# Input transposition and normalisation at the start of the heads phase: PSUM bank rotation, the source of the VectorE scaling, and the place of the first weight split

A Trainium2 kernel in raw Bass, reviewed for correctness before it was run.

## The reference

~~~python
import math, functools
import jax, jax.numpy as jnp
from jax import lax
import numpy as np
D_MODEL = 2048
BATCH = 1
SEQ = 256
DEPTH = 1
DEC_BATCH = 8
DEC_SEQ = 4
PAST_LEN = 1024
PAGE_SIZE = 128
A_HEADS = 8
A_DQK = 128
A_DV = 256
A_QK_W = A_HEADS * A_DQK
A_V_W = A_HEADS * A_DV
A_CHUNK = 64
GATE_CAP = 15.0
B_HEADS = 16
B_Q_LORA = 512
B_KV_LORA = 512
B_NOPE = 128
B_ROPE = 64
B_QK = B_NOPE + B_ROPE
B_V = 128
ROPE_THETA = 10000.0
Q_BLOCK = 128
ATTN_SCALE = B_QK ** -0.5
D_FF = 5632
CONV_W = 3
EPS = 1e-6
IN_SPLITS = (A_QK_W, A_QK_W, A_V_W, A_V_W, A_HEADS, A_HEADS, B_Q_LORA, B_KV_LORA, B_ROPE, D_MODEL, D_MODEL)
D_IN = sum(IN_SPLITS)
kernel_name = 'hybrid_mlstm_mla_convffn_step'
def rmsnorm(x, g):
    x32 = x.astype(jnp.float32)
    r = lax.rsqrt(jnp.mean(x32 * x32, axis=-1, keepdims=True) + EPS)
    return (x32 * r * g.astype(jnp.float32)).astype(x.dtype)
def soft_cap(x):
    return GATE_CAP * jnp.tanh(x / GATE_CAP)
def rope(x, pos):
    half = x.shape[-1] // 2
    freqs = ROPE_THETA ** (-jnp.arange(half, dtype=jnp.float32) / half)
    ang = pos.astype(jnp.float32)[..., None] * freqs
    cos = jnp.cos(ang).astype(x.dtype)
    sin = jnp.sin(ang).astype(x.dtype)
    x1, x2 = x[..., :half], x[..., half:]
    return jnp.concatenate([x1 * cos - x2 * sin, x2 * cos + x1 * sin], axis=-1)
def qk_norm(x_nope, x_rope, g_nope, g_rope):
    x = jnp.concatenate([x_nope, x_rope], axis=-1)
    return rmsnorm(x, jnp.concatenate([g_nope, g_rope, g_rope]))
def split_cols(z):
    parts = []
    off = 0
    for w in IN_SPLITS:
        parts.append(z[..., off:off + w])
        off += w
    return parts
def project_in(x, pos, g_attn_norm, w_in, b_gates, g_q_a, w_uq, g_qk_nope_q, g_qk_rope_q, g_kv_a):
    b, s, _ = x.shape
    xn = rmsnorm(x, g_attn_norm)
    z = jnp.einsum('bsd,de->bse', xn, w_in)
    qa, ka, va, oa, ia, fa, cq, ckv, kr, gate_a, gate_b = split_cols(z)
    q_a = qa.reshape(b, s, A_HEADS, A_DQK)
    k_a = ka.reshape(b, s, A_HEADS, A_DQK) * (A_DQK ** -0.5)
    v_a = va.reshape(b, s, A_HEADS, A_DV)
    i_pre = ia + b_gates[:A_HEADS]
    f_pre = fa + b_gates[A_HEADS:]
    q_b = jnp.einsum('bsc,che->bshe', rmsnorm(cq, g_q_a), w_uq)
    q_b = qk_norm(q_b[..., :B_NOPE], rope(q_b[..., B_NOPE:], pos[:, None]), g_qk_nope_q, g_qk_rope_q)
    c_kv = rmsnorm(ckv, g_kv_a)
    k_rope = rope(kr, pos)
    return q_a, k_a, v_a, i_pre, f_pre, oa, q_b, c_kv, k_rope, gate_a, gate_b
def mlstm_chunkwise(q, k, v, log_i, log_f, C0, n0, m0, chunk):
    bsz, nh, s, _ = q.shape
    nc = s // chunk
    def chunks(t):
        return jnp.moveaxis(t.reshape(t.shape[:2] + (nc, chunk) + t.shape[3:]), 2, 0)
    causal = jnp.tril(jnp.ones((chunk, chunk), dtype=bool))
    def step(carry, xc):
        C, n, m = carry
        qc, kc, vc, li, lf = xc
        bcum = jnp.cumsum(lf, axis=-1)
        log_w = bcum[..., :, None] - bcum[..., None, :] + li[..., None, :]
        log_w = jnp.where(causal, log_w, -jnp.inf)
        log_state = bcum + m[..., None]
        m_row = jnp.maximum(log_state, jnp.max(log_w, axis=-1))
        w = jnp.exp(log_w - m_row[..., None])
        w_state = jnp.exp(log_state - m_row)
        sc = jnp.einsum('bhld,bhsd->bhls', qc, kc) * w
        num = jnp.einsum('bhls,bhsv->bhlv', sc, vc) + w_state[..., None] * jnp.einsum('bhld,bhdv->bhlv', qc, C)
        den = jnp.sum(sc, axis=-1) + w_state * jnp.einsum('bhld,bhd->bhl', qc, n)
        h = num / jnp.maximum(jnp.abs(den), jnp.exp(-m_row))[..., None]
        b_last = bcum[..., -1]
        log_k = b_last[..., None] - bcum + li
        m_new = jnp.maximum(b_last + m, jnp.max(log_k, axis=-1))
        wk = jnp.exp(log_k - m_new[..., None])
        decay = jnp.exp(b_last + m - m_new)
        kw = kc * wk[..., None]
        C_new = decay[..., None, None] * C + jnp.einsum('bhsd,bhsv->bhdv', kw, vc)
        n_new = decay[..., None] * n + jnp.sum(kw, axis=2)
        return (C_new, n_new, m_new), h
    (C, n, m), h = lax.scan(step, (C0, n0, m0), tuple(chunks(t) for t in (q, k, v, log_i, log_f)))
    h = jnp.moveaxis(h, 0, 2).reshape(bsz, nh, s, v.shape[-1])
    return h, C, n, m
def mlstm_branch(q, k, v, i_pre, f_pre, o_pre, C0, n0, m0, g_out):
    b, s, nh, _ = q.shape
    f32 = jnp.float32
    tr = lambda t: jnp.swapaxes(t, 1, 2).astype(f32)
    log_i = soft_cap(i_pre.astype(f32))
    log_f = jax.nn.log_sigmoid(soft_cap(f_pre.astype(f32)))
    hid, C, n, m = mlstm_chunkwise(tr(q), tr(k), tr(v), tr(log_i), tr(log_f),
                                   C0.astype(f32), n0.astype(f32), m0.astype(f32), math.gcd(s, A_CHUNK))
    hid = jnp.swapaxes(hid, 1, 2)
    hid = rmsnorm(hid, g_out.reshape(nh, A_DV)).reshape(b, s, nh * A_DV).astype(o_pre.dtype)
    return hid * jax.nn.sigmoid(o_pre), C, n, m
def mla_keys(c_kv, k_rope, w_uk, g_kn, g_kr):
    k_nope = jnp.einsum('...sc,chd->...shd', c_kv, w_uk)
    k_r = jnp.broadcast_to(k_rope[..., None, :], k_nope.shape[:-1] + (B_ROPE,))
    return qk_norm(k_nope, k_r, g_kn, g_kr)
def mla_attend(q, k, c_kv, mask, w_uv):
    s = jnp.einsum('bqhe,bkhe->bhqk', q, k).astype(jnp.float32) * ATTN_SCALE
    s = jnp.where(mask, s, -jnp.inf)
    p = jax.nn.softmax(s, axis=-1).astype(c_kv.dtype)
    o_lat = jnp.einsum('bhqk,bkc->bqhc', p, c_kv)
    return jnp.einsum('bqhc,chv->bqhv', o_lat, w_uv)
def mla_prompt(q, c_kv, k_rope, w_uk, w_uv, g_kn, g_kr):
    b, s = q.shape[:2]
    k = mla_keys(c_kv, k_rope, w_uk, g_kn, g_kr)
    qb = math.gcd(s, Q_BLOCK)
    k_pos = jnp.arange(s)
    def block(i):
        start = i * qb
        q_blk = lax.dynamic_slice_in_dim(q, start, qb, axis=1)
        mask = k_pos[None, :] <= (start + jnp.arange(qb))[:, None]
        return mla_attend(q_blk, k, c_kv, mask, w_uv)
    o = lax.map(block, jnp.arange(s // qb))
    return jnp.moveaxis(o, 0, 1).reshape(b, s, B_HEADS * B_V)
def mla_sample(q, c_kv_new, k_rope_new, cache_kv_latent, cache_k_rope, page_table, layer, w_uk, w_uv, g_kn, g_kr):
    bd, s = q.shape[:2]
    past = page_table.shape[1] * cache_kv_latent.shape[2]
    k_pos = jnp.arange(past + s)
    q_pos = past + jnp.arange(s)
    mask = k_pos[None, :] <= q_pos[:, None]
    def one(args):
        pt, q_seq, c_new, r_new = args
        lat = jnp.concatenate([cache_kv_latent[layer, pt].reshape(past, B_KV_LORA).astype(c_new.dtype), c_new], axis=0)
        kr = jnp.concatenate([cache_k_rope[layer, pt].reshape(past, B_ROPE).astype(r_new.dtype), r_new], axis=0)
        k = mla_keys(lat, kr, w_uk, g_kn, g_kr)
        return mla_attend(q_seq[None], k[None], lat[None], mask, w_uv)[0]
    o = lax.map(one, (page_table, q, c_kv_new, k_rope_new))
    return o.reshape(bd, s, B_HEADS * B_V)
def conv_ffn(x, prev, w_up, w_conv, b_conv, w_down):
    s = x.shape[1]
    u = jnp.einsum('bsd,df->bsf', x, w_up)
    ext = jnp.concatenate([prev.astype(u.dtype), u], axis=1)
    c = b_conv + sum(ext[:, j:j + s] * w_conv[j] for j in range(CONV_W))
    gate, val = c[..., :D_FF], c[..., D_FF:]
    out = jnp.einsum('bsf,fd->bsd', jax.nn.silu(gate) * val, w_down)
    return out, ext[:, ext.shape[1] - (CONV_W - 1):]
def layer(x, pos, C0, n0, m0, conv0, attend, g_attn_norm, w_in, b_gates, g_q_a, w_uq, g_qk_nope_q, g_qk_rope_q,
          g_kv_a, g_mlstm_out, w_branch_a, w_branch_b, w_out, g_ffn_norm, w_up, w_conv, b_conv, w_down):
    q_a, k_a, v_a, i_pre, f_pre, o_pre, q_b, c_kv, k_rope, gate_a, gate_b = project_in(
        x, pos, g_attn_norm, w_in, b_gates, g_q_a, w_uq, g_qk_nope_q, g_qk_rope_q, g_kv_a)
    h_a, C, n, m = mlstm_branch(q_a, k_a, v_a, i_pre, f_pre, o_pre, C0, n0, m0, g_mlstm_out)
    h_b = attend(q_b, c_kv, k_rope)
    merged = jax.nn.sigmoid(gate_a) * (h_a @ w_branch_a) + jax.nn.sigmoid(gate_b) * (h_b @ w_branch_b)
    x = x + merged @ w_out
    f, conv_new = conv_ffn(rmsnorm(x, g_ffn_norm), conv0, w_up, w_conv, b_conv, w_down)
    return x + f, (c_kv, k_rope, C, n, m, conv_new)
def setup_inputs(seed: int = 0) -> dict:
    key = jax.random.key(seed)
    ks = jax.random.split(key, 40)
    f32 = jnp.float32
    n_pages = PAST_LEN // PAGE_SIZE
    n_used = DEC_BATCH * n_pages
    n_pool = n_used + (n_used + 3) // 4
    nrm = lambda k, shape, s=1.0: s * jax.random.normal(k, shape, f32)
    gain = lambda k, shape: 1.0 + 0.05 * jax.random.normal(k, shape, f32)
    b_gates = jnp.concatenate([nrm(ks[10], (DEPTH, A_HEADS), 0.01), 3.0 + nrm(ks[11], (DEPTH, A_HEADS), 0.5)], axis=-1)
    page_table = jax.random.permutation(ks[9], n_pool)[:n_used].reshape(DEC_BATCH, n_pages).astype(jnp.int32)
    return {
        'x_prompt': nrm(ks[0], (BATCH, SEQ, D_MODEL)),
        'x_sample': nrm(ks[1], (DEC_BATCH, DEC_SEQ, D_MODEL)),
        'cache_kv_latent': nrm(ks[2], (DEPTH, n_pool, PAGE_SIZE, B_KV_LORA)),
        'cache_k_rope': nrm(ks[3], (DEPTH, n_pool, PAGE_SIZE, B_ROPE)),
        'state_mlstm_C': nrm(ks[4], (DEPTH, DEC_BATCH, A_HEADS, A_DQK, A_DV), 0.2),
        'state_mlstm_n': nrm(ks[5], (DEPTH, DEC_BATCH, A_HEADS, A_DQK), 0.2),
        'state_mlstm_m': jax.random.uniform(ks[6], (DEPTH, DEC_BATCH, A_HEADS), f32, 0.0, 3.0),
        'state_conv': nrm(ks[7], (DEPTH, DEC_BATCH, CONV_W - 1, 2 * D_FF)),
        'page_table': page_table,
        'g_attn_norm': gain(ks[12], (DEPTH, D_MODEL)),
        'w_in': nrm(ks[13], (DEPTH, D_MODEL, D_IN), D_MODEL ** -0.5),
        'b_gates': b_gates,
        'g_q_a': gain(ks[14], (DEPTH, B_Q_LORA)),
        'w_uq': nrm(ks[15], (DEPTH, B_Q_LORA, B_HEADS, B_QK), B_Q_LORA ** -0.5),
        'g_qk_nope_q': gain(ks[16], (DEPTH, B_NOPE)),
        'g_qk_rope_q': gain(ks[17], (DEPTH, B_ROPE // 2)),
        'g_kv_a': gain(ks[18], (DEPTH, B_KV_LORA)),
        'w_uk': nrm(ks[19], (DEPTH, B_KV_LORA, B_HEADS, B_NOPE), B_KV_LORA ** -0.5),
        'w_uv': nrm(ks[20], (DEPTH, B_KV_LORA, B_HEADS, B_V), B_KV_LORA ** -0.5),
        'g_qk_nope_k': gain(ks[21], (DEPTH, B_NOPE)),
        'g_qk_rope_k': gain(ks[22], (DEPTH, B_ROPE // 2)),
        'g_mlstm_out': gain(ks[23], (DEPTH, A_V_W)),
        'w_branch_a': nrm(ks[24], (DEPTH, A_V_W, D_MODEL), A_V_W ** -0.5),
        'w_branch_b': nrm(ks[25], (DEPTH, B_HEADS * B_V, D_MODEL), (B_HEADS * B_V) ** -0.5),
        'w_out': nrm(ks[26], (DEPTH, D_MODEL, D_MODEL), D_MODEL ** -0.5),
        'g_ffn_norm': gain(ks[27], (DEPTH, D_MODEL)),
        'w_up': nrm(ks[28], (DEPTH, D_MODEL, 2 * D_FF), D_MODEL ** -0.5),
        'w_conv': nrm(ks[29], (DEPTH, CONV_W, 2 * D_FF), CONV_W ** -0.5),
        'b_conv': nrm(ks[30], (DEPTH, 2 * D_FF), 0.01),
        'w_down': nrm(ks[31], (DEPTH, D_FF, D_MODEL), D_FF ** -0.5),
    }
def reference(x_prompt, x_sample, cache_kv_latent, cache_k_rope, state_mlstm_C, state_mlstm_n, state_mlstm_m,
              state_conv, page_table, g_attn_norm, w_in, b_gates, g_q_a, w_uq, g_qk_nope_q, g_qk_rope_q, g_kv_a,
              w_uk, w_uv, g_qk_nope_k, g_qk_rope_k, g_mlstm_out, w_branch_a, w_branch_b, w_out, g_ffn_norm,
              w_up, w_conv, b_conv, w_down):
    f32 = jnp.float32
    bp, s_p, _ = x_prompt.shape
    s_s = x_sample.shape[1]
    past = page_table.shape[1] * cache_kv_latent.shape[2]
    pos_p = jnp.arange(s_p, dtype=jnp.int32)
    pos_s = past + jnp.arange(s_s, dtype=jnp.int32)
    hp, hs = x_prompt, x_sample
    new_p, new_s = [], []
    for l in range(DEPTH):
        wl = (g_attn_norm[l], w_in[l], b_gates[l], g_q_a[l], w_uq[l], g_qk_nope_q[l], g_qk_rope_q[l], g_kv_a[l],
              g_mlstm_out[l], w_branch_a[l], w_branch_b[l], w_out[l], g_ffn_norm[l], w_up[l], w_conv[l], b_conv[l],
              w_down[l])
        attend_p = functools.partial(mla_prompt, w_uk=w_uk[l], w_uv=w_uv[l], g_kn=g_qk_nope_k[l], g_kr=g_qk_rope_k[l])
        attend_s = functools.partial(mla_sample, cache_kv_latent=cache_kv_latent, cache_k_rope=cache_k_rope,
                                     page_table=page_table, layer=l, w_uk=w_uk[l], w_uv=w_uv[l],
                                     g_kn=g_qk_nope_k[l], g_kr=g_qk_rope_k[l])
        C0 = jnp.zeros((bp, A_HEADS, A_DQK, A_DV), f32)
        n0 = jnp.zeros((bp, A_HEADS, A_DQK), f32)
        m0 = jnp.zeros((bp, A_HEADS), f32)
        conv0 = jnp.zeros((bp, CONV_W - 1, 2 * D_FF), x_prompt.dtype)
        hp, st_p = layer(hp, pos_p, C0, n0, m0, conv0, attend_p, *wl)
        hs, st_s = layer(hs, pos_s, state_mlstm_C[l], state_mlstm_n[l], state_mlstm_m[l], state_conv[l], attend_s, *wl)
        new_p.append(st_p)
        new_s.append(st_s)
    dts = (cache_kv_latent.dtype, cache_k_rope.dtype, state_mlstm_C.dtype, state_mlstm_n.dtype,
           state_mlstm_m.dtype, state_conv.dtype)
    stk = lambda lst, i: jnp.stack([st[i] for st in lst], axis=0).astype(dts[i])
    kv_latent_p, k_rope_p, mlstm_C_p, mlstm_n_p, mlstm_m_p, conv_p = [stk(new_p, i) for i in range(6)]
    kv_latent_s, k_rope_s, mlstm_C_s, mlstm_n_s, mlstm_m_s, conv_s = [stk(new_s, i) for i in range(6)]
    return (hp, hs, kv_latent_p, k_rope_p, mlstm_C_p, mlstm_n_p, mlstm_m_p, conv_p,
            kv_latent_s, k_rope_s, mlstm_C_s, mlstm_n_s, mlstm_m_s, conv_s)
_drawn_inputs = setup_inputs
def setup_inputs(seed=0):
    import zlib
    import numpy as np
    out = dict(_drawn_inputs(seed))
    spreads = {}
    factors = {'cache_k_rope': 3.895,
     'g_q_a': 8.0,
     'g_qk_nope_q': 8.0,
     'g_qk_rope_q': 8.0,
     'g_qk_nope_k': 8.0,
     'g_qk_rope_k': 8.0,
     'g_mlstm_out': 3.666,
     'b_conv': 7.969}
    for name, (base, spread) in spreads.items():
        noise = np.random.default_rng([zlib.crc32(name.encode()), seed]).standard_normal(out[name].shape)
        drawn = base * np.exp(spread * noise) if base else spread * noise
        out[name] = __import__('jax').numpy.asarray(drawn.astype(out[name].dtype))
    for name, factor in factors.items():
        out[name] = (out[name] * factor).astype(out[name].dtype)
    return out
~~~

## The kernel before

This version passed the check below.

Parts that the change does not touch are left out, as marked.

~~~python
from contextlib import ExitStack
import math
import numpy as np
import concourse.bass as bass
from concourse import mybir
F32 = mybir.dt.float32
F32R = mybir.dt.float32r
I32 = mybir.dt.int32
ALU = mybir.AluOpType
ACT = mybir.ActivationFunctionType
AX = mybir.AxisListType
P = 128
D = 2048
KC = D // P
S_P, NB, S_S = 256, 8, 4
N_S = NB * S_S
T = S_P + N_S
TILES = [(0, 128), (128, 128), (256, 32)]
PAST, PAGE = 1024, 128
NPG = PAST // PAGE
NPOOL = 80
AH, DQK, DV = 8, 128, 256
BH, QL, KVL, NOPE, ROPE, BV = 16, 512, 512, 128, 64, 128
LC = KVL // P
BQK = NOPE + ROPE
SCALE = BQK ** -0.5
CAP = 15.0
FF = 5632
FC = FF // P
CW = 3
EPS = 1e-6
NEG = -1e30
O_Q, O_K, O_V, O_O = 0, 1024, 2048, 4096
O_I, O_CQ, O_CKV, O_KR, O_GA, O_GB = 6144, 6160, 6672, 7184, 7248, 9296
GRP = FC // 2
KD = GRP // 2
# ... lines 37 to 124 left out
def build(nc, A, O):
    ctx = ExitStack()
    def sb(stack, name, shape, dt=F32):
        return stack.enter_context(nc.sbuf_tensor(name, shape, dt))
    def lasting(name):
        return ctx.enter_context(nc.semaphore(name))
    phase_sems = []
    def sem(name):
        phase_sems.append(nc.alloc_semaphore(name=name))
# ... lines 134 to 139 left out
    NID = 2 * P + 1
    table_dram = nc.inline_tensor(table, "shape_tables").ap()
    table2_dram = nc.inline_tensor(table2, "turn_tables").ap()
    xT_dram = nc.dram_tensor("xT_scratch", (P, KC, T), F32, kind="Internal").ap()
    hb_dram = nc.dram_tensor("hb_scratch", (P, BH, T), F32, kind="Internal").ap()
    xnH_dram = nc.dram_tensor("xnH_scratch", (P, KC, T), F32, kind="Internal").ap()
    nm_dram = nc.dram_tensor("nm_scratch", (AH, T), F32, kind="Internal").ap()
    xnL_dram = nc.dram_tensor("xnL_scratch", (P, KC, T), F32, kind="Internal").ap()
    with ctx:
        bank = [ctx.enter_context(nc.psum_tensor(f"bank{i}", [P, 512], F32)) for i in range(8)]
        cst = sb(ctx, "cst", [P, table.shape[1]])
        vec = sb(ctx, "vec", [P, 60])
        gate_tok = sb(ctx, "gate_tok", [P, 3, 2 * AH])
        stage = sb(ctx, "stage", [P, 4, KC * P])
        XB, WB = 4 * KC * T, 8 * KC * P
# ... lines 155 to 158 left out
        ARENA = nc.sbuf_base - 2 * XB - 2 * WB
# ... lines 160 to 177 left out
        G_ATTN, G_FFN, G_ML, G_QA, G_KVA, G_NQ, G_NK, G_RQ, G_RK = 0, 16, 32, 48, 52, 56, 57, 58, 59
# ... lines 179 to 203 left out
        def split_hi(act, n, width=P, kc=KC):
# ... lines 205 to 208 left out
            act.activation(h, a, ACT.Copy).then_inc(w_hi, 1)
        def split_lo(dve, n, width=P, kc=KC):
            need(dve, w_hi, n.of(1, 1))
            a = stage[:, n.mod(4), :].rearrange("p (k m) -> p k m", m=P)[:, 0:kc, 0:width]
# ... lines 213 to 256 left out
        class Norm:
# ... lines 258 to 283 left out
            def vector(self, dve):
# ... lines 285 to 287 left out
                for c in range(self.n):
# ... lines 289 to 292 left out
                    else:
                        dst = self.src[:, c, :]
                    dve.scalar_tensor_tensor(dst, self.src[:, c, :], vec[:, self.gain + c:self.gain + c + 1], self.buf["r"][:],
                                             ALU.mult, ALU.mult).then_inc(nm["y"], 1)
                    if self.H is not None and c >= 1:
# ... lines 298 to 313 left out
        GW = 2 * BQK
        QCH, KCH, VCH = 0, BH // 2, BH // 2 + 4
        HB = BH // 2
        W0 = ROPE + 2 * AH
        h2 = ROPE // 2
        with ExitStack() as heads:
# ... lines 320 to 328 left out
            KT = arena("KT", [P, BH, S_P], XB)
# ... lines 330 to 336 left out
            rw = sb(heads, "rw", [P, 3 * P])
            rb = sb(heads, "rb", [P, T])
            ssx = sb(heads, "ssx", [P, 3])
            rc = sb(heads, "rc", [P, T])
# ... lines 341 to 345 left out
            sums = sb(heads, "sums_p", [P, 4, 2])
            t2_, s_sb = rb, rc[:, 0:S_P]
            x_tok = x_reg[:].rearrange("p (t d) -> p t d", t=3)
            qT = x_reg[:, 0:BH * T].rearrange("p (h t) -> p h t", h=BH)
            sqq = x_reg[:, BH * T:BH * T + 4 * T].rearrange("p (s t) -> p s t", s=4)
            xT = xT_reg[:].rearrange("p (k t) -> p k t", k=KC)
            qr = xT_reg[:, 0:HB * T].rearrange("p (h t) -> p h t", h=HB)
            sqk = xT_reg[:, HB * T:HB * T + 4 * T].rearrange("p (s t) -> p s t", s=4)
            sqr = xT_reg[:, (HB + 4) * T:(HB + 6) * T].rearrange("p (s t) -> p s t", s=2)
            smp = xT_reg[:, (HB + 6) * T:(HB + 6) * T + BH * N_S].rearrange("p (h s) -> p h s", h=BH)
            cqH, cqL = (qlat[:].rearrange("p k b o h s -> p (k b o h s)")[:, i * LC * T:(i + 1) * LC * T].rearrange("p (k t) -> p k t", k=LC) for i in range(2))
            yx = c_tok[:].rearrange("p t c -> p (t c)")[:, 0:4 * T].rearrange("p (k t) -> p k t", k=4)
            sqc = c_tok[:].rearrange("p t c -> p (t c)")[:, 0:LC * T].rearrange("p (k t) -> p k t", k=LC)
            uk2 = arena("uk2", [P, KVL], XB + BH * S_P * 4)
# ... lines 360 to 376 left out
            x_in = [sem(f"x_in{t}") for t in range(3)]
            x_t, x_cp, x_one, x_ss, x_rt, x_rc, x_rw, x_rb, x_re, x_y, x_H, x_L = (
                sem("x_" + x) for x in ("t", "cp", "one", "ss", "rt", "rc", "rw", "rb", "re", "y", "H", "L"))
            xT_out, xH_out, xL_out = sem("xT_out"), sem("xH_out"), sem("xL_out")
            c_land = [sem(f"c_land{s}") for s in range(4)]
# ... lines 382 to 403 left out
            PAIRS = BH // 2
            def uq_part(which, p):
                return ws[which][:, (p + 1) % 2, 0:LC * GW].rearrange("p (k m) -> p k m", k=LC)
            with nc.Block() as blk:
                @blk.sync
                def _(sp):
                    sp.dma_start(cst[:, 0:NID], table_dram[:, 0:NID]).then_inc(id_in, 16)
                    sp.dma_start(x_tok[0:N_S, 2, :], A["x_sample"].rearrange("b s d -> (b s) d")).then_inc(x_in[2], 16)
                    for t in range(2):
                        sp.dma_start(x_tok[:, t, :], A["x_prompt"][0, t * P:(t + 1) * P]).then_inc(x_in[t], 16)
                    sp.wait_ge(rows_zero, 1)
                    for name, r0, nr in (("g_attn_norm", G_ATTN, 16), ("g_ffn_norm", G_FFN, 16), ("g_mlstm_out", G_ML, 16),
                                         ("g_q_a", G_QA, 4), ("g_kv_a", G_KVA, 4), ("g_qk_nope_q", G_NQ, 1), ("g_qk_nope_k", G_NK, 1)):
                        sp.dma_start(rows[r0:r0 + nr, :], A[name][0].rearrange("(c p) -> c p", p=P)).then_inc(rows_in, 16)
# ... lines 418 to 442 left out
                        else:
                            sp.wait_ge(v_mm, 2 * (i - VCH) + 2)
                    def chunk(i):
                        if i < 4:
                            sp.wait_ge(w_lo, N0 + i - 3)
                        else:
                            read(i - 4)
                        view, c0, width = ((uq_v, i * GW, GW) if i < KCH else (uk_v, (i - KCH) * 512, 512) if i < VCH else
                                           (uv_v, (i - VCH) * 512, 512))
                        sp.dma_start(chunk_of(i, width), view[:, :, c0:c0 + width]).then_inc(c_land[slot_of(i)], 16)
                    chunk(0)
                    chunk(1)
                    sp.wait_ge(x_cp, KC)
                    sp.dma_start(xT_dram, xT).then_inc(xT_out, 16)
                    for i in range(2, 6):
                        chunk(i)
                    sp.wait_ge(x_L, KC)
                    sp.dma_start(xnL_dram, xnL[:].bitcast(F32)).then_inc(xL_out, 16)
                    chunk(6)
                    sp.wait_ge(x_H, KC)
                    sp.dma_start(xnH_dram, xnH[:].bitcast(F32)).then_inc(xH_out, 16)
                    for i in range(7, VCH):
                        chunk(i)
                    sp.wait_ge(kg_r, 2)
                    store(sp, kr_p, krr[:, 0:2, :])
                    store(sp, kr_s, krr[0:N_S, 2, :])
                    sp.wait_ge(ct_ev, 3)
                    store(sp, kv_p, c_tok[:, 0:2, :])
                    store(sp, kv_s, c_tok[0:N_S, 2, :])
                    for i in range(VCH, VCH + 4):
                        chunk(i)
                    def uk_again(g):
                        read(VCH + g)
                        sp.dma_start(chunk_of(VCH + g, 512), uk_v[:, :, g * 512:(g + 1) * 512]).then_inc(uk_land[g], 16)
                    def out(p):
                        sp.wait_ge(e_oev, 2 * p + 2)
                        sp.dma_start(hb_dram[:, 2 * p:2 * p + 2, 0:S_P], ho[:, p % 2]).then_inc(e_st[p % 2], 16)
                    uk_again(0)
                    uk_again(1)
                    for p in range(PAIRS):
                        out(p)
                        if p == 2:
                            uk_again(2)
                        if p == 4:
                            uk_again(3)
                @blk.tensor
                def _(pe):
                    pe.wait_ge(id_in, 16)
                    for t in (2, 0, 1):
                        pe.wait_ge(x_in[t], 16)
                    def turn_x(c):
                        need(pe, x_cp, c - 2)
                        for t, (t0, n) in enumerate(TILES):
                            tr = pe.transpose(bank[4 + c % 3][:, t0:t0 + n], x_tok[0:n, t, c * P:(c + 1) * P], ident[0:n, 0:n])
                        tr.then_inc(x_t, 1)
                    for c in range(3):
                        turn_x(c)
                    pe.wait_ge(rows_in, 16 * 15)
                    pe.transpose(bank[3][:, 0:60], rows[:], ident[0:60, 0:60]).then_inc(vec_t, 1)
                    pe.wait_ge(x_rw, 1)
                    for t, (t0, n) in enumerate(TILES):
                        mm = pe.matmul(bank[7][:, t0:t0 + n], rw[0:n, t * P:(t + 1) * P], ident[0:n, 0:n], start=True, stop=True)
                    mm.then_inc(x_rb, 1)
                    def half(n, k):
                        out_ = bank[n][:, 0:T]
                        w_ = ws["hi"][:, n, k * P:(k + 1) * P]
                        pe.matmul(out_, w_, xnH[:, k, :], start=k == 0, stop=False)
                        pe.matmul(out_, w_, xnL[:, k, :], start=False, stop=False)
                    for c in range(3, 7):
                        turn_x(c)
                    for k in range(0, KC, 2):
                        for c in range(k, k + 2):
                            pe.wait_ge(x_L, c + 1)
                            for n in range(2):
                                if c == 0:
                                    pe.wait_ge(w_hi, n + 1)
                                half(n, c)
                        for c in range(k + 7, min(k + 9, KC)):
                            turn_x(c)
                    for n in range(2):
                        pe.wait_ge(w_lo, n + 1)
                        for k in range(KC):
                            mm = pe.matmul(bank[n][:, 0:T], ws["lo"][:, n, k * P:(k + 1) * P], xnH[:, k, :], start=False, stop=k == KC - 1)
                        mm.then_inc(w_done, 1)
                    def latent_sums(i, b):
                        for c in range(LC):
                            pe.wait_ge(z_free[c], i + 1)
                            mm = pe.matmul(b[:, 0:T], ones, sqc[:, c, :], start=c == 0, stop=c == LC - 1)
                        mm.then_inc(a_sum, 1)
                    pe.wait_ge(vec_in, 1)
                    for n in range(2, 9):
                        block(pe, At(n), At(n), lambda k: xnH[:, k, :], lambda k: xnL[:, k, :], width=W0 if n == 8 else P)
                        if n == 4:
                            pe.wait_ge(x_re, 1)
                            latent_sums(0, bank[7])
                    def queries(p):
                        w_, wl = uq_part("hi", p), uq_part("lo", p)
                        pe.wait_ge(uq_hi, p + 1)
                        pe.wait_ge(uq_lo, p + 1)
                        def product(out, w, wl):
                            for k in range(LC):
                                pe.matmul(out, w(k), cqH[:, k, :], start=k == 0, stop=False)
                                pe.matmul(out, w(k), cqL[:, k, :], start=False, stop=False)
                                mm = pe.matmul(out, wl(k), cqH[:, k, :], start=False, stop=k == LC - 1)
                            return mm
# ... lines 548 to 578 left out
                    def ra(p):
                        return y[:, p % 2, :]
                    pe.wait_ge(x_cp, KC)
                    pe.wait_ge(cst_in, 16)
                    pe.wait_ge(cp_in, 16)
                    pe.wait_ge(cq_lo, 1)
                    for p in range(PAIRS):
                        queries(p)
                        if p == 0:
                            latent_sums(1, bank[5])
                            pe.wait_ge(z_free[0], 3)
                            for t, (t0, n) in enumerate(TILES):
                                tr = pe.transpose(bank[6][0:n, t * W0:(t + 1) * W0], zkr[:, t0:t0 + n], ident[0:W0, 0:W0])
                            tr.then_inc(kg_t, 1)
                        else:
# ... lines 594 to 635 left out
                    def latent_rows(t):
                        need(pe, ct_ev, t)
                        t0, n = TILES[t]
                        for k in range(LC):
                            tr = pe.transpose(bank[7][0:n, k * P:(k + 1) * P], ckvT[:, k, t0:t0 + n], ident)
                        tr.then_inc(ct_t, 1)
                    pe.wait_ge(a_n, 2 * LC)
                    for h in range(BH + 3):
# ... lines 644 to 648 left out
                        if h == 1:
                            pe.wait_ge(kg_d, 1)
                            for t, (t0, n) in enumerate(TILES):
                                tr = pe.transpose(bank[4][:, t0:t0 + n], krr2[0:n, t].rearrange("p a e -> p (a e)"), ident[0:n, 0:n])
                            tr.then_inc(r_t, 1)
                            pe.wait_ge(q_smp, 3 * PAIRS)
# ... lines 655 to 728 left out
                        pe.wait_ge(e_nm, 2 * h + 2)
                        if h == 0:
                            pe.wait_ge(u_ab, 4)
                        need(pe, e_tev, h)
                        for d in range(3):
                            tr = pe.transpose(bank[6][:, d * P:(d + 1) * P], sm[:, h % 4, d * P:(d + 1) * P], ident)
                        tr.then_inc(e_t, 1)
                    def values(h):
                        pe.wait_ge(e_tev, h + 1)
                        pe.wait_ge(v_ev, 2 * (h // 4) + 2)
                        if h == 0:
                            pe.wait_ge(u_l, 4 * LC)
                        need(pe, e_oev, h)
                        cols = slice(h * BV, (h + 1) * BV)
                        pe.matmul(bank[7][:, 0:S_P], vv[:, 0, cols], pT[:, h % 2, 0:S_P], start=True, stop=False)
                        pe.matmul(bank[7][:, P:S_P], vv[:, 1, cols], pT[:, h % 2, S_P:], start=False, stop=True).then_inc(e_o, 1)
                    def step(p):
                        turn_p(2 * p)
                        if p:
                            values(2 * p - 1)
                        turn_p(2 * p + 1)
                        if p < 4:
                            values_of(2 + p // 2, p % 2)
                        if p + 2 < PAIRS:
                            scores(p + 2)
                        values(2 * p)
                    values_of(0, 0)
                    values_of(0, 1)
                    absorbed(3)
                    new_keys()
                    scores(0)
                    values_of(1, 0)
                    values_of(1, 1)
                    scores(1)
                    for p in range(PAIRS):
                        step(p)
                    values(BH - 1)
                @blk.scalar
                def _(act):
                    act.wait_ge(id_in, 16)
                    act.wait_ge(x_one, 1)
                    junk = KT[:].rearrange("p (t h) s -> p t (h s)", t=2)
                    for i, t in enumerate((2, 0, 1)):
                        n = TILES[t][1]
                        act.wait_ge(x_in[t], 16)
                        need(act, x_ss, i - 1)
                        act.activation(junk[0:n, i % 2], x_tok[0:n, t, :], ACT.Square, accum_out=ssx[0:n, t:t + 1]).then_inc(x_ss, 1)
                    act.wait_ge(x_ss, 3)
                    act.activation(ssx[:], ssx[:], ACT.Sqrt, scale=1.0 / D, bias=eps).then_inc(x_rt, 1)
                    def copied(c):
                        act.wait_ge(x_t, c + 1)
                        act.activation(xT[:, c, :], bank[4 + c % 3][:, 0:T], ACT.Copy).then_inc(x_cp, 1)
                    def high(c):
                        act.wait_ge(x_y, c + 1)
                        act.activation(xnH[:, c, :], yx[:, c % 4, :], ACT.Copy).then_inc(x_H, 1)
                    for c in range(3):
                        copied(c)
                    act.wait_ge(x_rb, 1)
                    act.activation(rb[:], bank[7][:, 0:T], ACT.Copy).then_inc(x_re, 1)
                    split_hi(act, At(0))
                    for c in range(KC):
                        if c + 3 < KC:
                            copied(c + 3)
                        high(c)
                        if c == 1:
                            split_hi(act, At(1))
                    def uq_high(p):
                        landed(act, p)
                        act.wait_ge(w_done, 8 + min(p, 1))
                        need(act, c_done, p - 1)
                        w_ = chunk_of(p, GW).rearrange("p k (a e) -> p k a e", a=2)
                        h_ = uq_part("hi", p)
                        for k in range(LC):
                            act.activation(h_[:, k, 0:2 * NOPE].rearrange("p (a e) -> p a e", a=2), w_[:, k, :, 0:NOPE], ACT.Copy)
                        ins = act.activation(h_[:, :, 2 * NOPE:].rearrange("p k (a e) -> p k a e", a=2), w_[:, :, :, NOPE:], ACT.Copy)
                        ins.then_inc(uq_hi, 1)
                    def root(i, b):
                        act.wait_ge(a_sum, i + 1)
                        need(act, a_n, LC * i)
                        act.activation(rc[:], b[:, 0:T], ACT.Sqrt, scale=1.0 / QL, bias=eps).then_inc(a_rt, 1)
                    def small(m):
                        act.wait_ge(w_done, m + 1)
                        z = bank[m % 4]
                        if m == 8:
                            act.activation(zkr[:], z[0:W0, 0:T], ACT.Copy).then_inc(z_free[0], 1)
                            return
                        dst = cqT if m < 4 else ckvT
                        act.activation(dst[:, m % 4, :], z[:, 0:T], ACT.Copy)
                        if m >= 4:
                            act.wait_ge(a_sum, 1)
                        act.activation(sqc[:, m % 4, :], z[:, 0:T], ACT.Square).then_inc(z_free[m % 4], 1)
                    for n in range(2, 9):
                        if n == 8:
                            act.wait_ge(gates_in, 16)
                        split_hi(act, At(n), width=W0 if n == 8 else P)
                        small(n - 2)
                        if n == 6:
                            root(0, bank[7])
                        if n == 7:
                            act.wait_ge(a_n, LC)
                            act.activation(cqH, cqT[:], ACT.Copy).then_inc(cq_hi, 1)
                    small(7)
                    uq_high(0)
# ... lines 832 to 945 left out
                    scaled(1)
                    values_of(1, 0)
                    values_of(1, 1)
                    for p in range(PAIRS):
                        turned_p(2 * p)
                        if p:
                            out(2 * p - 1)
                        turned_p(2 * p + 1)
                        if p + 1 < PAIRS:
                            exps(2 * p + 2)
                            exps(2 * p + 3)
                            scaled(2 * p + 2)
                            scaled(2 * p + 3)
                        if p < 4:
                            values_of(2 + p // 2, p % 2)
                        out(2 * p)
                    out(BH - 1)
                @blk.gpsimd
                def _(pool):
                    for c in range(KC):
                        pool.wait_ge(x_H, c + 1)
                        pool.tensor_tensor(xnL[:, c, :], yx[:, c % 4, :], xnH[:, c, :].bitcast(F32), ALU.subtract).then_inc(x_L, 1)
                    for p in range(PAIRS):
                        for a in range(2):
                            h = 2 * p + a
                            pool.wait_ge(q_sq, h + 1)
                            pool.tensor_copy(smp[:, h, :], sqq[:, h % 4, S_P:]).then_inc(q_smp, 1)
                        pool.wait_ge(q_rsq, p + 1)
                        pool.tensor_copy(sqrS[:, p, :], sqr[:, p % 2, S_P:]).then_inc(q_smp, 1)
                    pool.wait_ge(c_done, PAIRS)
                    for h in range(BH):
                        pool.wait_ge(k_sq, h + 1)
                        pool.tensor_copy(sqkS[:, h, :], sqk[:, h % 4, S_P:]).then_inc(k_smp, 1)
                @blk.vector
                def _(dve):
                    dve.memset(rows[:], 0.0).then_inc(rows_zero, 1)
                    dve.memset(ssx[:], 1.0).then_inc(x_one, 1)
                    dve.memset(krg[:], 0.0).then_inc(kg_z, 1)
                    dve.memset(cnH[:].bitcast(F32), 0.0).then_inc(cn_z, 1)
                    dve.memset(cnL[:].bitcast(F32), 0.0).then_inc(cn_z, 1)
                    dve.wait_ge(x_rt, 1)
                    dve.reciprocal(ssx[:], ssx[:]).then_inc(x_rc, 1)
                    dve.wait_ge(x_rc, 1)
                    dve.tensor_copy(rw[:].rearrange("p (t m) -> p t m", t=3), ssx[:].unsqueeze(2).broadcast_to([P, 3, P])).then_inc(x_rw, 1)
                    dve.wait_ge(vec_t, 1)
                    dve.tensor_copy(vec[:], bank[3][:, 0:60]).then_inc(vec_in, 1)
                    dve.wait_ge(vec_in, 1)
                    dve.scalar_tensor_tensor(gq[:, 0:1], vec[:, G_NQ:G_NQ + 1], SCALE, vec[:, G_NK:G_NK + 1], ALU.mult, ALU.mult).then_inc(q_g, 1)
                    dve.scalar_tensor_tensor(gq[:, 1:2], vec[:, G_RQ:G_RQ + 1], SCALE, vec[:, G_RK:G_RK + 1], ALU.mult, ALU.mult).then_inc(q_g, 1)
                    dve.wait_ge(x_re, 1)
                    for c in range(KC):
                        dve.wait_ge(x_cp, c + 1)
                        need(dve, x_L, c - 3)
                        dve.scalar_tensor_tensor(yx[:, c % 4, :], xT[:, c, :], vec[:, G_ATTN + c:G_ATTN + c + 1], rb[:], ALU.mult, ALU.mult).then_inc(x_y, 1)
                        if c == 12:
                            split_lo(dve, At(0))
                    split_lo(dve, At(1))
                    def latent(i, dst, gain):
                        dve.wait_ge(a_rt, i + 1)
                        dve.reciprocal(rc[:], rc[:]).then_inc(a_rc, 1)
                        dve.wait_ge(a_rc, i + 1)
                        for c in range(LC):
                            dve.scalar_tensor_tensor(dst[:, c, :], dst[:, c, :], vec[:, gain + c:gain + c + 1], rc[:], ALU.mult, ALU.mult).then_inc(a_n, 1)
                    def uq_low(p):
                        dve.wait_ge(uq_hi, p + 1)
                        w_ = chunk_of(p, GW).rearrange("p k (a e) -> p k a e", a=2)
                        h_, l_ = uq_part("hi", p), uq_part("lo", p)
                        for k in range(LC):
                            dve.tensor_tensor(l_[:, k, 0:2 * NOPE].rearrange("p (a e) -> p a e", a=2), w_[:, k, :, 0:NOPE],
                                              h_[:, k, 0:2 * NOPE].rearrange("p (a e) -> p a e", a=2).bitcast(F32), ALU.subtract)
                        dve.tensor_tensor(l_[:, :, 2 * NOPE:].rearrange("p k (a e) -> p k a e", a=2), w_[:, :, :, NOPE:],
                                          h_[:, :, 2 * NOPE:].rearrange("p k (a e) -> p k a e", a=2).bitcast(F32), ALU.subtract).then_inc(uq_lo, 1)
                    for n in range(2, 9):
                        split_lo(dve, At(n), width=W0 if n == 8 else P)
                        if n == 6:
                            latent(0, cqT, G_QA)
                        if n == 7:
                            dve.wait_ge(cq_hi, 1)
                            dve.tensor_tensor(cqL, cqT[:], cqH.bitcast(F32), ALU.subtract).then_inc(cq_lo, 1)
                    dve.wait_ge(cst_in, 16)
                    dve.wait_ge(cp_in, 16)
                    uq_low(0)
                    uq_low(1)
                    def rotated(p):
                        dve.wait_ge(q_ra, p + 1)
                        dve.tensor_tensor(qr[:, p, :], y[:, p % 2, :], cosT, ALU.mult).then_inc(q_c, 1)
                        dve.wait_ge(q_pm, p + 1)
                        need(dve, q_rot, p)
                        dve.tensor_tensor(t2_[:], bank[6][:, 0:T], sinT, ALU.mult).then_inc(q_t2, 1)
                        dve.wait_ge(q_t2, p + 1)
                        dve.wait_ge(q_c, p + 1)
                        dve.tensor_tensor(qr[:, p, :], qr[:, p, :], t2_[:], ALU.add).then_inc(q_rot, 1)
                    def key_rope():
                        dve.wait_ge(kg_ev, 2)
                        k1, k2 = krg[:, :, 0:h2], krg[:, :, h2:ROPE]
                        for j, (x, w) in enumerate(((k1, cos), (k2, sin), (k2, cos), (k1, sin))):
                            dve.tensor_tensor(rot[:, j], x, w, ALU.mult).then_inc(kg_m, 1)
                        dve.wait_ge(kg_m, 4)
                        dve.tensor_tensor(krr[:, :, 0:h2], rot[:, 0], rot[:, 1], ALU.subtract).then_inc(kg_r, 1)
                        dve.tensor_tensor(krr[:, :, h2:], rot[:, 2], rot[:, 3], ALU.add).then_inc(kg_r, 1)
                        dve.wait_ge(kg_r, 2)
                        dve.tensor_copy(krr2[:, :, 1, :], krr).then_inc(kg_d, 1)
                    def new_latents():
                        dve.wait_ge(cn_z, 2)
                        dve.tensor_copy(cnH[:, :, 0:N_S], ckvT[:, :, S_P:]).then_inc(cn_h, 1)
                        dve.wait_ge(cn_h, 1)
                        dve.tensor_tensor(cnL[:, :, 0:N_S], ckvT[:, :, S_P:], cnH[:, :, 0:N_S].bitcast(F32), ALU.subtract).then_inc(cn_l, 1)
# ... lines 1053 to 1154 left out
        with ExitStack() as ph:
            NJ = NPG + 1
            HQ = BH * S_S
            HALF = NPG // 2
            GC = 512
            UC = BH * NOPE + 2 * HQ
            GROUPS = [(0, 3), (3, 6), (6, 9), (9, 12), (12, 16)]
            KG = len(GROUPS)
# ... lines 1163 to 1204 left out
            M = sb(ph, "M", [P, 2, 3, AH])
# ... lines 1206 to 1213 left out
            MT = spare[0:AH, 992:992 + 2 * T].rearrange("p (x t) -> p x t", x=2)
# ... lines 1215 to 1246 left out
            with nc.Block() as blk:
# ... lines 1248 to 1523 left out
                def _(dve):
# ... lines 1525 to 1702 left out
                    dve.tensor_copy(ol[:, 0:2 * P], bank[0][:, 0:2 * P]).then_inc(f_hq, 1)
                    split_lo(dve, At(N0))
        kept.close()
        recycle()
        N_A = N0 + 6 * AH
        GATES = 8
# ... lines 1709 to 1716 left out
        DVE_ = DV + 1
        with ExitStack() as ph:
# ... lines 1719 to 1724 left out
            W = sb(ph, "W", [P, 416])
# ... lines 1726 to 1740 left out
            H = {x: sem("h_" + x) for x in names}
# ... lines 1742 to 1746 left out
            LAST = AH - 1
# ... lines 1748 to 1761 left out
            with nc.Block() as blk:
# ... lines 1763 to 1952 left out
                def _(dve):
                    def step(h, j):
# ... lines 1955 to 1997 left out
                        if j == 3:
                            for c in range(2):
                                dve.wait_ge(H["ht"], h.of(2, c + 1))
                                read_out(dve, h, 5)
                                need(dve, H["L"], h.of(2))
                                dve.scalar_tensor_tensor(yh[:, c, :], bank[4 + c][:, 0:T], vec[:, bass.ds(h.of(2, G_ML + c), 1)], so[:, c, :],
                                                         ALU.mult, ALU.mult).then_inc(H["y"], 1)
                            for c in range(2):
# ... lines 2006 to 2019 left out
                    def heads_(h, n, blocks, chain):
                        for j in range(steps(h)):
                            if blocks:
                                split_lo(dve, n + (j + 1))
                            if chain and j < 6:
                                step(h - 1, j)
# ... lines 2026 to 2035 left out
        N_B = N_A + 2 * KC
        N_O = N_B + 2 * KC
        N_U = N_O + KC
# ... lines 2039 to 2053 left out
        HB_PIECES = [(2, 0, 3), (3, 3, 6), (4, 6, 9), (5, 9, 12), (6, 12, 14), (7, 14, 16)]
# ... lines 2055 to 2065 left out
        with nc.Block() as blk:
# ... lines 2067 to 2079 left out
            def _(pe):
# ... lines 2081 to 2083 left out
                def pair_a(c):
                    for m in range(4):
                        H_, L_ = (xnH, xnL) if m % 2 else (haH, haL)
# ... lines 2087 to 2089 left out
                def pair_b(c):
                    for m in range(4):
                        H_, L_ = (xnH, xnL) if m % 2 else (hbH, hbL)
# ... lines 2093 to 2128 left out
            def _(dve):
                for i in range(GATES):
                    n = At(N_A + GATES + i)
                    split_lo(dve, n + 1)
                    for j, (p, q0, q1) in enumerate(HB_PIECES):
                        if p == i:
# ... lines 2135 to 2138 left out
                def pair_a(c):
                    for m in range(4):
                        split_lo(dve, at_a(c, m + 1))
                        if m % 2:
                            z, g = at_a(c, m - 1), at_a(c, m)
# ... lines 2144 to 2149 left out
                def pair_b(c):
                    for m in range(4):
                        split_lo(dve, at_b(c, m + 1))
                        if m % 2:
                            z, g = at_b(c, m - 1), at_b(c, m)
# ... lines 2155 to 2166 left out
        CR = 2 * NB + CW + 1
        QF = 2 * FC // 8
        EXT = 2 + S_P + NB * (2 + S_S)
        CE = EXT - 2
        NX = GRP - KC
        PER_G = 2 * GRP + 2 * KC
# ... lines 2173 to 2182 left out
        a32 = sb(ctx, "a32", [P, 2, T])
        rb = sb(ctx, "rb_f", [P, T])
        cvo, yb, yl = out_rows[:, 0:18 * P].rearrange("p (r m) -> p r m", m=P), out_rows[:, 18 * P:24 * P], out_rows[:, 24 * P:30 * P]
        yb, yl = (b.rearrange("p (t m) -> p t m", t=3) for b in (yb, yl))
# ... lines 2187 to 2227 left out
        with nc.Block() as blk:
# ... lines 2229 to 2361 left out
            def _(act):
# ... lines 2363 to 2366 left out
                def high(c):
                    n = At(N_O + c)
                    act.wait_ge(z_free[n.mod(4)], n.div(4, 1))
                    act.activation(xnH[:, c, :], hT[:, c, :], ACT.Copy, scale=vec[:, G_FFN + c:G_FFN + c + 1]).then_inc(n_H, 1)
                    need(act, n_acc, c - 1)
                    act.activation(sqs[:, c % 2, :], hT[:, c, :], ACT.Square).then_inc(n_sq, 1)
# ... lines 2373 to 2382 left out
                act.wait_ge(n_sum, 1)
                act.activation(rb[:], bank[7][:, 0:T], ACT.Sqrt, scale=1.0 / D, bias=eps).then_inc(n_rt, 1)
                for g in range(2):
                    def up(j, beyond=False):
# ... lines 2387 to 2477 left out
            def _(dve):
# ... lines 2479 to 2483 left out
                def low(c):
                    dve.wait_ge(n_H, c + 1)
                    dve.scalar_tensor_tensor(xnL[:, c, :], hT[:, c, :], vec[:, G_FFN + c:G_FFN + c + 1], xnH[:, c, :].bitcast(F32),
                                             ALU.mult, ALU.subtract).then_inc(n_L, 1)
                for c in range(KC):
                    if c:
                        added(c - 1)
                    split_lo(dve, At(N_O + c + 1))
                    if c:
                        low(c - 1)
                added(KC - 1)
                low(KC - 1)
                split_lo(dve, At(N_U + 1))
                dve.wait_ge(n_rt, 1)
                dve.reciprocal(rb[:], rb[:]).then_inc(n_r, 1)
                dve.wait_ge(u_zero, 1)
                dve.wait_ge(n_r, 1)
                for g in range(2):
                    def up(j, beyond=False):
                        for m in range(4):
# ... lines 2504 to 2507 left out
                            z = bank[n.mod(4)]
                            dve.tensor_tensor(e[:, kind, a, 2:2 + S_P], z[:, 0:S_P], rb[:, 0:S_P], ALU.mult)
                            dve.tensor_tensor(samples(e[:, kind, a])[:, :, 2:], z[:, S_P:T].rearrange("p (b s) -> p b s", b=NB),
                                              rb[:, S_P:].rearrange("p (b s) -> p b s", b=NB), ALU.mult).then_inc(z_free[n.mod(4)], 1)
                            split_lo(dve, n + 2, kc=KD if last_up(j, m) else KC)
                            row = bass.ds(conv_row(g, j, m), 1)
                            c_ = cc[:, kind, a, 0:CE]
# ... lines 2515 to 2533 left out
                    def down(c):
                        for m in range(4):
# ... lines 2536 to 2541 left out
                            if not (last and g == 1):
                                split_lo(dve, n + 2, kc=KC if last else KD)
                    down_bodies(dve, down)
                k = 3 * (KC // 2 - 1)
                dve.wait_ge(y_t, k + 2)
                dve.tensor_copy(yl[:, 1, :], bank[5][:, 0:2 * P]).then_inc(y_mid, 1)
OUTPUTS = {
# ... lines 2549 to 2556 left out
def kernel(**inputs):
# ... lines 2558 to 2561 left out
    for name, value in inputs.items():
        a = np.ascontiguousarray(value)
        arrays[f"in_{name}_dram"] = a
        ins[name] = nc.dram_tensor(f"in_{name}_dram", a.shape, mybir.dt.from_np(a.dtype), kind="ExternalInput").ap()
    for i, (name, shape) in enumerate(OUTPUTS.items()):
        outs[name] = nc.dram_tensor(f"out_{i}_dram", shape, F32, kind="ExternalOutput").ap()
# ... lines 2568 to 2571 left out
~~~

## The change

The change shortens the chain from the transposed input to the normalised activations. VectorE now scales each transposed chunk straight out of PSUM as soon as `x_t` announces it, instead of waiting for ScalarE to copy it to `xT`. The transposes rotate over four banks (4, 5, 6, 2) instead of three, and a bank is reused only after both the ScalarE copy and the VectorE scaling have read it. The first weight split on VectorE moves behind the loop so that it does not hold up the scaling.

~~~diff
--- before.py
+++ after.py
@@ -490,11 +490,12 @@
                     pe.wait_ge(id_in, 16)
                     for t in (2, 0, 1):
                         pe.wait_ge(x_in[t], 16)
                     def turn_x(c):
-                        need(pe, x_cp, c - 2)
+                        need(pe, x_cp, c - 3)
+                        need(pe, x_y, c - 3)
                         for t, (t0, n) in enumerate(TILES):
-                            tr = pe.transpose(bank[4 + c % 3][:, t0:t0 + n], x_tok[0:n, t, c * P:(c + 1) * P], ident[0:n, 0:n])
+                            tr = pe.transpose(bank[(4, 5, 6, 2)[c % 4]][:, t0:t0 + n], x_tok[0:n, t, c * P:(c + 1) * P], ident[0:n, 0:n])
                         tr.then_inc(x_t, 1)
                     for c in range(3):
                         turn_x(c)
                     pe.wait_ge(rows_in, 16 * 15)
@@ -776,9 +777,9 @@
                     act.wait_ge(x_ss, 3)
                     act.activation(ssx[:], ssx[:], ACT.Sqrt, scale=1.0 / D, bias=eps).then_inc(x_rt, 1)
                     def copied(c):
                         act.wait_ge(x_t, c + 1)
-                        act.activation(xT[:, c, :], bank[4 + c % 3][:, 0:T], ACT.Copy).then_inc(x_cp, 1)
+                        act.activation(xT[:, c, :], bank[(4, 5, 6, 2)[c % 4]][:, 0:T], ACT.Copy).then_inc(x_cp, 1)
                     def high(c):
                         act.wait_ge(x_y, c + 1)
                         act.activation(xnH[:, c, :], yx[:, c % 4, :], ACT.Copy).then_inc(x_H, 1)
                     for c in range(3):
@@ -993,13 +994,12 @@
                     dve.scalar_tensor_tensor(gq[:, 0:1], vec[:, G_NQ:G_NQ + 1], SCALE, vec[:, G_NK:G_NK + 1], ALU.mult, ALU.mult).then_inc(q_g, 1)
                     dve.scalar_tensor_tensor(gq[:, 1:2], vec[:, G_RQ:G_RQ + 1], SCALE, vec[:, G_RK:G_RK + 1], ALU.mult, ALU.mult).then_inc(q_g, 1)
                     dve.wait_ge(x_re, 1)
                     for c in range(KC):
-                        dve.wait_ge(x_cp, c + 1)
+                        dve.wait_ge(x_t, c + 1)
                         need(dve, x_L, c - 3)
-                        dve.scalar_tensor_tensor(yx[:, c % 4, :], xT[:, c, :], vec[:, G_ATTN + c:G_ATTN + c + 1], rb[:], ALU.mult, ALU.mult).then_inc(x_y, 1)
-                        if c == 12:
-                            split_lo(dve, At(0))
+                        dve.scalar_tensor_tensor(yx[:, c % 4, :], bank[(4, 5, 6, 2)[c % 4]][:, 0:T], vec[:, G_ATTN + c:G_ATTN + c + 1], rb[:], ALU.mult, ALU.mult).then_inc(x_y, 1)
+                    split_lo(dve, At(0))
                     split_lo(dve, At(1))
                     def latent(i, dst, gain):
                         dve.wait_ge(a_rt, i + 1)
                         dve.reciprocal(rc[:], rc[:]).then_inc(a_rc, 1)
~~~

## The check

The check is the build for the chip, then a run in the instruction-level simulator with its race detector on. The run must end, and the outputs must be finite and agree with the reference within bounds. The ways it can end:

A. it passes
B. a data race: two accesses to the same memory (SBUF, PSUM or DRAM) that nothing orders, a PSUM bank conflict among them
C. a semaphore race: a wait that different increments can meet, or an increment or clear that is not ordered with a wait and can change what the wait sees
D. deadlock or hang: instructions wait on each other for ever, whether the build finds the cycle, the simulator stops, or the run times out
E. NaN or inf turns up in an output or on the way
F. wrong values: finite, but they differ from the reference by more than the check allows
G. a read of memory that was never written or still holds another tile's data, or an access out of bounds
H. the build refuses the kernel: no space, an operand or instruction that the hardware rules do not allow, or a check of the builder such as low-precision accumulation
I. the chip stops the program with an error

## The review, before the run

**Two readers of one bank (least trusted).** `copied(c)` on ScalarE waits `act.wait_ge(x_t, c + 1)` and reads `bank[(4, 5, 6, 2)[c % 4]]`. VectorE now also waits only `dve.wait_ge(x_t, c + 1)` and reads the same 288 columns of the same bank. Before, it waited on `x_cp` and read SBUF `xT`, so only ScalarE touched the bank.

For c = 0..2 the two reads are still ordered. VectorE waits `x_re`, which ScalarE raises after `copied(0..2)`.

From c = 3 nothing orders them. `copied(3)` follows `split_hi(act, At(0))`, while VectorE reaches chunk 3 through `x_t` alone. Later chunks release both engines on the same increment. The other waits (`x_L >= c-3` on VectorE, `x_y` before `high(c)` on ScalarE) concern earlier chunks, or come after the copy.

No bytes are corrupted in the ordinary sense, since both are reads. The Trainium skill's "PSUM — Partial Sum Buffer" page, however, counts ScalarE read against VectorE read on one bank and quadrant as a collision, measured on every execute. All four quadrants are shared here. If the detector applies that rule, this fails; if it only pairs accesses with a write, it passes. Nothing in the visible code orders the pair.

**Bank reuse by TensorE.** Chunk c takes the bank of chunk c-4. `need(pe, x_cp, c - 3)` and `need(pe, x_y, c - 3)` mean chunk c-4 has been copied and scaled. For c = 4 both need 1; for c = 15 both need 12. Correct.

**Bank 2 against projection block 2.** Chunks 3, 7, 11 and 15 use bank 2. Before `block` for n = 2, TensorE has waited `x_L >= 16`. That follows `x_H >= 16`, which needs `x_y >= 16` and comes after `copied(15)` in ScalarE order. Both readers of chunk 15 are therefore finished. Banks 0, 1, 3 and 7 are disjoint from the rotation. Later users of banks 4–6 are covered by the same chain and by `pe.wait_ge(x_cp, KC)`.

**Deadlock.** `turn_x(4..6)` needs `x_cp` and `x_y` of 1 to 3. VectorE chunks 0..2 need only `x_t >= 3` and `x_re`, both produced earlier.

In the loop, `x_L >= k+2` needs `copied(k+4)`, hence `x_t >= k+5`. TensorE has by then issued transposes through `k+6`. `turn_x(k+8)` needs `x_y >= k+5`. VectorE chunk k+4 for that needs `x_t >= k+5` and `x_L >= k+1`, both available. No cycle.

**Moved split.** `split_lo(dve, At(0))` needs `w_hi >= 1` and raises `w_lo`. TensorE waits for `w_lo` only after the whole k loop, and no `x_*` wait in the visible loop depends on it. The order of the splits for n = 0 and n = 1 is unchanged, so counts match.

**`yx` slots.** Four slots, still guarded by `need(dve, x_L, c - 3)`. The pool subtraction follows ScalarE's read through `x_H`. Safe.

**`xT`.** ScalarE still writes all 16 chunks and the DMA to `xT_dram` waits `x_cp >= KC`. Removing VectorE's read adds no hazard there. VectorE's later writes into that region still follow ScalarE through `a_rt` and `q_ra`.

**Semaphores.** Each of `x_t`, `x_cp` and `x_y` has one incrementing engine and 16 increments. Extra waiters do not make a wait ambiguous.

**Operands and numerics.** `scalar_tensor_tensor` takes one PSUM tensor, a per-partition scalar and SBUF `rb`; the mLSTM step already uses a PSUM input in this form. All 288 columns are written by three transposes before `x_t`. The value is the same fp32 that the copy would have delivered.

Chances: A 0.42, B 0.50, C 0.01, D 0.02, E 0.01, F 0.01, G 0.01, H 0.01, I 0.01.

Forecast: B.

## The result

The version failed with a data race.

~~~text
PsumBankConflict: PSUM bank conflict (core 0): Activation READ(bank2) and the earlier DVE READ(bank2) both use PSUM bank 2, partitions 0-31, and nothing orders them: the earlier instruction is DVE instruction #14 and engine Activation is only synchronized with DVE instructions through #7. Two engines may not access one 2048-byte PSUM bank within the same 32-partition quadrant at the same time, reads included and whether or not their bytes overlap (here partitions 0-127 on DVE and 0-127 on Activation): the bank is one single-ported RAM per partition and the hardware does not arbitrate. On trn2 the NEFF runs to completion and NRT reports TRAINIUM_NC_ERROR_TYPE_PSUM_COLLISION (NRT_EXEC_COMPLETED_WITH_ERR, code 1004), a colliding read can return corrupted data and a colliding Activation or DVE write is mostly dropped; measured for every pairing of a PE write, an Activation read or write and a DVE read or write in one block, clean across quadrants and across banks. Order the two with a semaphore wait, or put them on different banks. (neuron-cc's scheduler fences such pairs, in a pass concourse does not run; Tile serializes the accesses to each PSUM bank.)
Prior Instruction I-2547 : DVE TensorScalarPtr wait:S[x_t]>=4 out=[dt.float32@c_tok_set+864:[[1536, 128], [1, 288]]] in=[dt.float32@bank2_set:[[512, 128], [1, 288]], dt.float32@vec_set+3:[[60, 128], [1, 1]], dt.float32@rb_set:[[288, 128], [1, 288]]] op0=AluOpType.mult reverse0=False op1=AluOpType.mult reverse1=False apply_transpose=False is_tensor_scalar_addr=False is_scalar_tensor_tensor=True is_tensor_tensor_scan=False negate_second_output=False  update:S[x_y]++1
Current Instruction I-1772 : ACT Activation wait:S[x_t]>=4 out=[dt.float32@xT_reg_set+864:[[4608, 128], [1, 288]]] in=[dt.float32@bank2_set:[[512, 128], [1, 288]], 0, 1, 0] func=ActivationFunctionType.Copy  update:S[x_cp]++1
~~~

## The repair

A later version passed the same check. Against the failing version:

~~~diff
--- before.py
+++ after.py
@@ -989,19 +989,19 @@
                     dve.wait_ge(x_rc, 1)
                     dve.tensor_copy(rw[:].rearrange("p (t m) -> p t m", t=3), ssx[:].unsqueeze(2).broadcast_to([P, 3, P])).then_inc(x_rw, 1)
                     dve.wait_ge(vec_t, 1)
                     dve.tensor_copy(vec[:], bank[3][:, 0:60]).then_inc(vec_in, 1)
                     dve.wait_ge(vec_in, 1)
                     dve.scalar_tensor_tensor(gq[:, 0:1], vec[:, G_NQ:G_NQ + 1], SCALE, vec[:, G_NK:G_NK + 1], ALU.mult, ALU.mult).then_inc(q_g, 1)
                     dve.scalar_tensor_tensor(gq[:, 1:2], vec[:, G_RQ:G_RQ + 1], SCALE, vec[:, G_RK:G_RK + 1], ALU.mult, ALU.mult).then_inc(q_g, 1)
                     dve.wait_ge(x_re, 1)
                     for c in range(KC):
-                        dve.wait_ge(x_t, c + 1)
+                        dve.wait_ge(x_cp, c + 1)
                         need(dve, x_L, c - 3)
                         dve.scalar_tensor_tensor(yx[:, c % 4, :], bank[(4, 5, 6, 2)[c % 4]][:, 0:T], vec[:, G_ATTN + c:G_ATTN + c + 1], rb[:], ALU.mult, ALU.mult).then_inc(x_y, 1)
                     split_lo(dve, At(0))
                     split_lo(dve, At(1))
                     def latent(i, dst, gain):
                         dve.wait_ge(a_rt, i + 1)
                         dve.reciprocal(rc[:], rc[:]).then_inc(a_rc, 1)
                         dve.wait_ge(a_rc, i + 1)
                         for c in range(LC):
~~~

## Why

**The fault.** Two engines read the same PSUM bank for the same chunk, and nothing orders the reads. ScalarE's `copied(c)` waits `act.wait_ge(x_t, c + 1)` and reads `bank[(4, 5, 6, 2)[c % 4]][:, 0:T]`. After the change, VectorE waits `dve.wait_ge(x_t, c + 1)` and reads the same slice. One TensorE increment therefore releases both.

In the old code VectorE read `xT` in SBUF after `x_cp`, so ScalarE alone read the bank.

**Why chunk 3 is the first.** For c = 0, 1 and 2 the order survives by accident. ScalarE issues those copies before the activation that raises `x_re`, and VectorE waits `x_re` before its loop. Chunk 3 has `3 % 4 = 3`, which selects bank 2, and its wait is `x_t >= 4`.

The message matches on every count. Both instructions carry `wait:S[x_t]>=4` and read `bank2_set`. Their output offsets, `c_tok_set+864` and `xT_reg_set+864`, are 3 × 288.

**The numbers in the message.** Counting VectorE instructions from one in the printed code:

- five memsets are 1 to 5;
- the reciprocal is 6 and the `rw` copy that raises `x_rw` is 7;
- the `vec` copy is 8 and the two `gq` operations are 9 and 10;
- chunks 0 to 3 are 11 to 14.

So `#14` is chunk 3's scaling. `#7` is the `x_rw` producer, which reaches ScalarE through TensorE's `pe.wait_ge(x_rw, 1)` and then `x_rb`. ScalarE knows nothing of VectorE after that when it runs `copied(3)`.

**Later chunks.** They have the same gap.

- Before `copied(c)`, ScalarE has run `high(c - 4)`, which guarantees only `x_y >= c - 3`.
- VectorE's `need(dve, x_L, c - 3)` reaches ScalarE only through `high(c - 4)`, which follows `copied(c - 1)` in code order.

Neither covers chunk c itself, so by this count chunks 3 to 15 are all unordered. The tool stopped at the first.

**The repair.** One line changes: `dve.wait_ge(x_t, c + 1)` becomes `dve.wait_ge(x_cp, c + 1)`. `x_cp` is raised by the copy itself, so chunk c's VectorE read starts only after ScalarE's read of that bank has completed.

The opposite direction was already closed. `copied(c + 4)` needs `x_t >= c + 5`, and `turn_x(c + 4)` waits `x_y >= c + 1`. Both directions are now ordered by semaphores, so this is a cure.

**What has no part in the fault.** The four-bank rotation, the PSUM operand of the scaling and the moved `split_lo(dve, At(0))` all stay in the passing version. `need(pe, x_y, c - 3)` also stays and is required, because TensorE must not overwrite a bank that VectorE is still reading. With the repair, `need(pe, x_cp, c - 3)` is implied by it.

**What is not settled.** The repair puts ScalarE's copy back in front of VectorE's scaling, which the change had set out to avoid. No timing is shown, so what remains of the gain is unknown. Whether reading `xT` again would do as well with four banks was not run.

## On a chip

Yes, if the two reads overlap in time. The Trainium skill's page "PSUM — Partial Sum Buffer" reports that a ScalarE read against a VectorE read on one bank and quadrant raised the collision error in all 20 executes tried, with colliding readers mostly getting wrong data. The tool message also counts such a pair as a collision and says that a colliding read can return corrupted data. Whether these two instructions would overlap on a given run is not shown.

## The review in hindsight

The review forecast B and found the cause. The deciding step was the comparison of `act.wait_ge(x_t, c + 1)` with `dve.wait_ge(x_t, c + 1)`, with chunks 0 to 2 excused by `x_re` and chunk 3 named as the first unordered one. That is exactly where the tool stopped.

One flaw is real. The review says "No bytes are corrupted in the ordinary sense, since both are reads", and then leaves 0.42 on a pass in case the detector pairs only accesses that include a write. The page it cites in the next sentence says that colliding reads return wrong data. The check lists a PSUM bank conflict under B, so once it had written that nothing visible orders the pair, little ground was left for so high a chance of passing.

Its closures on bank reuse by TensorE, bank 2 against projection block 2 and the moved split fit the repaired version, which keeps those lines and passes. Its deadlock count rested on VectorE's `x_t` wait, which the repair replaced, so the passing run does not test that count as written.

## What to carry to other kernels

When a change moves an operand from an SBUF copy to the PSUM bank the copy was made from, list every engine that touches the bank and find a semaphore path between each pair, reads against reads included. Two consumers on different engines released by the same producer increment are not ordered with each other by that increment. A chain that orders the first few trips may come from the prologue, so repeat the check on the first trip of the steady loop. Waiting on the other reader's completion semaphore orders the pair, and the bank's next writer must then wait for the last reader.
